# A change to a kernel

A Trainium2 kernel in raw Bass. Each change is traced through the code before it is run; then its result is given, and at the end why.

## The inputs

From the reference program:

~~~python
D_MODEL = 2048
BATCH = 1
SEQ = 256
DEPTH = 1
DEC_BATCH = 8
DEC_SEQ = 4
PAST_LEN = 2048
PAGE_SIZE = 128
N_HEADS = 8
HEAD_DIM = 128
ATTN_WIDTH = N_HEADS * HEAD_DIM
IDX_HEADS = 16
IDX_DIM = 64
TOPK_MAX = 256
CONV_WIDTH = D_MODEL // 2
CONV_K = 3
D_FF = 4 * D_MODEL
N_BUCKETS = 32
MAX_DISTANCE = 128
Q_BLOCK = 64
EPS = 1e-6
SPLITS = (ATTN_WIDTH, ATTN_WIDTH, ATTN_WIDTH,
          IDX_HEADS * IDX_DIM, IDX_DIM, IDX_HEADS,
          CONV_WIDTH, CONV_WIDTH, CONV_WIDTH,
          D_MODEL, D_MODEL)
N_IN = sum(SPLITS)
kernel_name = "hybrid_dsa_shortconv_gated_step"
_drawn_inputs = setup_inputs
def setup_inputs(seed: int = 0) -> dict:
    key = jax.random.key(seed)
    ks = jax.random.split(key, 20)
    n_pages = PAST_LEN // PAGE_SIZE
    n_pool = (DEC_BATCH * n_pages * 5) // 4
    nrm = lambda k, shape, scale: jax.random.normal(k, shape, jnp.float32) * scale
    page_table = jax.random.permutation(ks[0], n_pool)[:DEC_BATCH * n_pages].reshape(DEC_BATCH, n_pages).astype(jnp.int32)
    return {
        "x_prompt": nrm(ks[1], (BATCH, SEQ, D_MODEL), 1.0),
        "x_sample": nrm(ks[2], (DEC_BATCH, DEC_SEQ, D_MODEL), 1.0),
        "cache_k": nrm(ks[3], (DEPTH, n_pool, PAGE_SIZE, N_HEADS, HEAD_DIM), 1.0),
        "cache_v": nrm(ks[4], (DEPTH, n_pool, PAGE_SIZE, N_HEADS, HEAD_DIM), 1.0),
        "cache_kidx": nrm(ks[5], (DEPTH, n_pool, PAGE_SIZE, IDX_DIM), 1.0),
        "state_conv": nrm(ks[6], (DEPTH, DEC_BATCH, CONV_K - 1, CONV_WIDTH), 1.0),
        "page_table": page_table,
        "rel_bias": nrm(ks[7], (N_BUCKETS, N_HEADS), 0.1),
        "norm_mix_g": 1.0 + nrm(ks[8], (DEPTH, D_MODEL), 0.01),
        "w_in": nrm(ks[9], (DEPTH, D_MODEL, N_IN), D_MODEL ** -0.5),
        "conv_w": nrm(ks[10], (DEPTH, CONV_K, CONV_WIDTH), CONV_K ** -0.5),
        "w_pa": nrm(ks[11], (DEPTH, ATTN_WIDTH, D_MODEL), ATTN_WIDTH ** -0.5),
        "w_pb": nrm(ks[12], (DEPTH, CONV_WIDTH, D_MODEL), CONV_WIDTH ** -0.5),
        "w_o": nrm(ks[13], (DEPTH, D_MODEL, D_MODEL), D_MODEL ** -0.5),
        "norm_mlp_g": 1.0 + nrm(ks[14], (DEPTH, D_MODEL), 0.01),
        "w_mlp_in": nrm(ks[15], (DEPTH, D_MODEL, D_FF), D_MODEL ** -0.5),
        "w_mlp_out": nrm(ks[16], (DEPTH, D_FF, D_MODEL), D_FF ** -0.5),
        "norm_final_g": 1.0 + nrm(ks[17], (D_MODEL,), 0.01),
    }
def setup_inputs(seed=0):
    import zlib
    import numpy as np
    out = dict(_drawn_inputs(seed))
    spreads = {}
    factors = {'rel_bias': 42.596,
     'norm_mix_g': 3.937,
     'norm_mlp_g': 37.381,
     'norm_final_g': 31.854,
     'cache_k': 4.249,
     'cache_v': 4.803,
     'cache_kidx': 4.708}
    for name, (base, spread) in spreads.items():
        noise = np.random.default_rng([zlib.crc32(name.encode()), seed]).standard_normal(out[name].shape)
        drawn = base * np.exp(spread * noise) if base else spread * noise
        out[name] = __import__('jax').numpy.asarray(drawn.astype(out[name].dtype))
    for name, factor in factors.items():
        out[name] = (out[name] * factor).astype(out[name].dtype)
    return out
~~~

## The kernel

This version passes the check below. Parts that the changes do not touch are left out, as marked.

~~~python
from contextlib import ExitStack
import concourse.bass as bass
from concourse import mybir
ALU = mybir.AluOpType
ACT = mybir.ActivationFunctionType
F32 = mybir.dt.float32
I32 = mybir.dt.int32
F32R = mybir.dt.float32r
U32 = mybir.dt.uint32
AX_X = mybir.AxisListType.X
P = 128
D = 2048
KT = D // P
SEQ = 256
DB, DT = 8, 4
NS = DB * DT
TOK = SEQ + NS
H, HD = 8, 128
AW = H * HD
IH, ID = 16, 64
CW = 1024
CT = CW // P
DFF = 4 * D
PAST, PS = 2048, 128
NPG = PAST // PS
POOL = DB * NPG * 5 // 4
TOPK = 256
TOPP = 64
NB = 32
UNITS = TOPK // 4
NEG = -3.0e38
MARK = -3.3e38
CUT = -3.2e38
OFF = -1.0e30
EPS = 1e-6
QKS = float(HD) ** -0.5
BUCKET_LO = list(range(17)) + [19, 21, 24, 27, 31, 35, 40, 46, 52, 59, 67, 77, 87, 99, 113]
CK = 8
CN = 256
RING = 4
TW = 384
# ... lines 42 to 46 left out
NIN = GB0 + D
SEGS = [QI0, Q0, K0, V0, CX0, CC0, CB0]
CONST_P = [("ident", P), ("rs", 4 * P), ("rall", P), ("rnew", P), ("s32", NS), ("b4", P), ("ok4", 4),
           ("iota", NPG), ("tpos", 1), ("nd", DT)]
CONST_E = [("onehot", TW), ("amask", DB * P), ("causal", 3 * P), ("pgsel", P), ("r8", 1)]
def offsets(layout):
    at, out = 0, {}
    for name, n in layout:
        out[name] = (at, n)
        at += n
    return out, at
CP, CPW = offsets(CONST_P)
CE, CEW = offsets(CONST_E)
class Chain:
    def __init__(self, eng, sem):
        self.eng, self.sem, self.n, self.base = eng, sem, 0, None
    def __call__(self, ins):
        ins.then_inc(self.sem, 1)
        self.n += 1
        self.eng.wait_ge(self.sem, self.n if self.base is None else self.base + self.n)
    def enter(self, t, per):
        self.base, self.per, self.n0 = t * per, per, self.n
    def leave(self, times):
        assert self.n - self.n0 == self.per, (self.n - self.n0, self.per)
        self.n = self.n0 + self.per * times
        self.base = None
def build(nc, I, O):
    with ExitStack() as ctx:
        place = {}
        top = [-(-nc.sbuf_base // 64) * 64]
        def sb(name, shape, dt=F32, at=None):
            n = 4
            for d in shape[1:]:
                n *= d
            if at is None:
                at, top[0] = top[0], top[0] + -(-n // 32) * 32
            place[name] = at
            return nc.alloc_sbuf_tensor_at(name, shape, dt, offset=at)
        def view(t, a, shape, parts=P):
            n = 1
            for s in shape:
                n *= s
            v = t[0:parts, a:a + n]
            if len(shape) == 1:
                return v
            names = "abcd"[:len(shape)]
            return v.rearrange(f"p ({' '.join(names)}) -> p {' '.join(names)}", **dict(zip(names, shape)))
        wring = sb("wring", [P, RING, CK, CN])
        xT = sb("xT", [P, KT, TOK])
        hA = sb("hA", [P, KT, TOK])
        zB = sb("zB", [P, KT, TOK])
        G = sb("G", [P, 2 * KT * TOK])
# ... lines 99 to 102 left out
        qrep = sb("qrep", [P, AW])
# ... lines 104 to 118 left out
        rinv = sb("rinv", [P, TOK])
        gcol = sb("gcol", [P, 3 * KT + 3 * CT])
# ... lines 121 to 123 left out
        sp = sb("sp", [P, 2, H, NS])
# ... lines 125 to 135 left out
        ones = sb("ones", [P, P])
        eps = sb("eps", [P, 1])
        XH, XL = sb("XH", [P, KT, TOK], F32R, at=place["qT"]), sb("XL", [P, KT, TOK], F32R, at=place["uv"])
        YH, YL = sb("YH", [P, KT, TOK], F32R, at=place["hA"]), sb("YL", [P, KT, TOK], F32R, at=place["G"] + 4 * KT * TOK)
        WH = sb("WH", [P, 2, CK, CN], F32R, at=place["wring"] + 2 * 4 * CK * CN)
        WL = sb("WL", [P, 2, CK, CN], F32R, at=place["uv"] + 4 * KT * TOK)
        raw = [wring[:, i // 2, CK // 2 * (i % 2):CK // 2 * (i % 2) + CK // 2, :] for i in range(4)]
        VH = sb("VH", [P, 4, 2, CN], F32R, at=place["wring"] + 2 * 4 * CK * CN)
        VL = sb("VL", [P, 4, 2, CN], F32R, at=place["wring"] + 3 * 4 * CK * CN)
        hH, hL = sb("hH", [P, KT, TOK], F32R, at=place["xT"]), sb("hL", [P, KT, TOK], F32R, at=place["hA"])
        assert place["uv"] + 4 * KT * TOK + 4 * 2 * CK * CN <= place["vnrep"] + 4 * AW
        def flat(t):
            return t[:].rearrange("p a b -> p (a b)")
# ... lines 149 to 159 left out
        GA, GB = view(G, 0, [KT, TOK]), view(G, KT * TOK, [KT, TOK])
# ... lines 161 to 168 left out
        gN = kf[0:3 * KT + 3 * CT, CEW:CEW + P]
        hN = GA
        tr = view(zf, 0, [2, 2, TOK])
        sq = zB
        stN = kvf[0:2 * DB, 3 * AW:4 * AW]
        table = view(uv, 0, [4, TW])
        rl = view(uv, 0, [2, 512])
# ... lines 176 to 181 left out
        qswap = view(sp[:].rearrange("p a h n -> p (a h n)"), 0, [H, NS])
        uN = knrep[0:18, :]
        eq, eqp = sc[:, 0:1024].rearrange("p (u g) -> p u g", g=NPG), sc[:, 1024:2048].rearrange("p (u g) -> p u g", g=NPG)
        osb = qrep[:, 0:2 * P]
        smx, smt = lps[0][0:H, 0:P], lps[0][0:H, P:P + NS]
        def const(name, rows=P):
            where, t = (CP, cp) if name in CP else (CE, ce)
            a, n = where[name]
            return t[0:rows, a:a + n]
        PM = ctx.enter_context(nc.psum_tensor("PM", [P, 8, 512], F32))
        S = {n: ctx.enter_context(nc.semaphore(n)) for n in (
# ... lines 193 to 201 left out
            "sp_ready unit_summed o_copied ot_done ot_copied "
            "ul_ready ul_turned ul_copied u_out res_add relu_raw y_turned y_copied y_out "
            "ptT_in ptT_ready prow_sum prow_ready wh_ready wl_ready xh_ready xl_ready yh_ready yl_ready mix_sum dve_step "
            "ident_in y_moved x_saved x_back hh_ready hl_ready vh_ready vl_ready").split()}
        ld = [ctx.enter_context(nc.semaphore(f"weights_in{i}")) for i in range(RING)]
        ks = [ctx.enter_context(nc.semaphore(f"rows_in{i}")) for i in range(4)]
        pages_in = [ctx.enter_context(nc.semaphore(f"pages_in{i}")) for i in range(DB)]
        tabs = [ctx.enter_context(nc.semaphore(f"table_out{i}")) for i in range(4)]
        x_store = nc.dram_tensor("x_store", [P, KT * TOK], F32, kind="Internal").ap()
        scratch = nc.dram_tensor("bias_scratch", [H, P * (TW + 1)], F32, kind="Internal").ap()
        NPAIR = 4 * len(SEGS) + 16
        UNIT = 8
        C_MIX = UNIT * NPAIR
        C_WO = C_MIX + 16
        C_MLP = C_WO + 16
# ... lines 217 to 219 left out
            def load(out, name, pair, a, k, sem):
                src = I[name][bass.ds(pair, 1), :, a * CN:(a + k) * CN].rearrange("o p n -> p (o n)")
                eng.dma_start(out.rearrange("p k n -> p (k n)"), src).then_inc(sem, 16)
            def win(p, t=None):
                for i in range(4):
                    if t is not None:
                        eng.wait_ge(S["vl_ready"], t * UNIT + (UNIT * p + 2 * i - 6))
                    elif p:
                        eng.wait_ge(S["vl_ready"], UNIT * p + 2 * i - 6)
                    load(raw[i], "w_in", p if t is None else t + p, CK // 2 * i, CK // 2, ld[i])
# ... lines 230 to 234 left out
            def turn2(chunks, split):
                for i, (name, pair, a) in enumerate(chunks):
                    if split is None and i < 2:
                        eng.wait_ge(S["vl_ready"], C_MIX - 4 + 2 * i + 2)
                    elif split is None:
                        eng.wait_ge(S["wl_ready"], i - 1)
                    else:
                        eng.wait_ge(S["wl_ready"], split + i)
                    load(wring[:, i % 2], name, pair, a, CK, ld[i % 2])
            def mix_chunks(t):
                return [("w_pa" if i % 2 else "w_pb", t * 2 + i // 2, 0) for i in range(4)]
# ... lines 246 to 269 left out
        def _(pe):
            def bank(i, a=0, n=512, rows=P, r0=0):
                return PM[r0:r0 + rows, i, a:a + n]
            def transpose(out, in_):
                n = in_.shape[0]
                return pe.transpose(out, in_, cp[0:n, 0:n])
            def win_half(p, half, t=None):
                def at(scale, n):
                    return n if t is None else t * scale + n
# ... lines 279 to 293 left out
            def win_turns(p0, times, between=None):
                with pe.Fori(0, times) as t:
                    for i in range(4):
                        win_half(p0 + i // 2, i % 2, t)
                        if between:
                            between(t, i)
            def product3(i, split, b0, rhs, k0, first, last):
                pe.wait_ge(S["wl_ready"], split)
                rh, rl_ = rhs
                for o in range(2):
                    for k in range(CK):
                        wh, wl = (w[:, i % 2, k, o * P:o * P + P] for w in (WH, WL))
                        out = bank(b0 + o, 0, TOK)
                        pe.matmul(out, wh, rh[:, k0 + k, :], start=(first and k == 0), stop=False)
                        pe.matmul(out, wh, rl_[:, k0 + k, :], start=False, stop=False)
                        m = pe.matmul(out, wl, rh[:, k0 + k, :], start=False, stop=(last and k == CK - 1))
                m.then_inc(S["chunk_used"], 1)
            def wide(base, rhs, done, n0, before, m0, norm=None):
                def turn(t, first):
                    for i in range(4):
                        if first:
                            pe.wait_ge(before, m0 - 1 if i == 0 else m0)
                            if norm is not None and i < 2:
                                pe.wait_ge(S["xl_ready"], norm + 4 * (i + 1))
                        elif i % 2 == 0:
                            pe.wait_ge(done, t * 2 + (n0 + i // 2 - 1))
                        product3(i, t * 4 + (base - C_MIX + i + 1), 2 * (i // 2), rhs, CK * (i % 2), i % 2 == 0, i % 2 == 1)
                turn(0, True)
                with pe.Fori(1, 4) as t:
                    turn(t, False)
            def sum_squares(n, b):
                for k in range(KT):
                    pe.wait_ge(S["sq_ready"], KT * n + k + 1)
                    m = pe.matmul(bank(b, 0, TOK), ones[:], (sq if n else hA)[:, k, :], start=(k == 0), stop=(k == KT - 1))
                m.then_inc(S["sumsq"], 1)
            pe.wait_ge(S["ident_in"], 16)
            pe.wait_ge(S["x_in"], 48)
            for k in range(KT):
# ... lines 332 to 337 left out
            pe.wait_ge(S["gains_in"], 64)
            transpose(bank(0, 0, 3 * KT + 3 * CT), gN).then_inc(S["gains_turned"], 1)
            pe.wait_ge(S["consts_set"], 2)
            sum_squares(0, 1)
            pe.wait_ge(S["early_in"], 16)
            pe.wait_ge(S["ptT_ready"], 1)
            pe.matmul(bank(5, 0, DB), const("pgsel", NPG), ptTf[:], start=True, stop=True).then_inc(S["prow_sum"], 1)
            pe.wait_ge(S["rb_in"], 16)
            for h in range(H):
                if h >= 2:
                    pe.wait_ge(S["tab_copied"], h - 1)
                pe.matmul(bank(6 + h % 2, 0, TW), rb[:, h:h + 1].to_broadcast([NB, P]), const("onehot", NB),
                          start=True, stop=True).then_inc(S["tab_done"], 1)
            tok_tiles = ((0, P), (P, P), (SEQ, NS))
            pe.wait_ge(S["consts_in"], 16)
# ... lines 353 to 384 left out
            def turn_keys(b):
                pe.wait_ge(pages_in[b], 16)
                for c in range(2):
                    at = 2 * b + c
                    if at >= 3:
                        pe.wait_ge(S["kp_copied"], at - 2)
                    for g in range(4):
                        m = transpose(bank(4 + at % 3, g * P, P), rawk[b][:, 4 * c + g, :])
                    m.then_inc(S["kp_turned"], 1)
            def scores(b, c):
                at = 3 * b + c
                if at >= 2:
                    pe.wait_ge(S["sscore_relu"], at - 1)
                if c < 2:
                    pe.wait_ge(S["kp_copied"], 2 * b + 2)
                for e in range(2 if c < 2 else 1):
                    r = ID * e
                    rhs = kiP[r:r + ID, b % 2, 512 * c:512 * c + 512] if c < 2 else kiT[0:ID, SEQ + DT * b:SEQ + DT * b + DT]
                    m = pe.matmul(PM[r:r + ID, at % 2, 0:rhs.shape[1]], qs2[r:r + ID, b].rearrange("p h t -> p (h t)"), rhs,
                                  start=True, stop=True)
                m.then_inc(S["sscore_done"], 1)
            def combine(b, c):
                at = 3 * b + c
                pe.wait_ge(S["sscore_relu"], at + 1)
                if c < 2:
                    m = pe.matmul(bank(2 + c, 0, 512, 2 * NS), Wc[:, b, :], rl[:, at % 2, :], start=(b == 0), stop=(b == DB - 1))
                else:
                    m = pe.matmul(bank(7, 0, DT, NS), Wc[0:ID, b, 0:NS], rl[0:ID, at % 2, 0:DT], start=(b == 0), stop=(b == DB - 1))
                m.then_inc(S["scomb_done"], 1)
# ... lines 414 to 427 left out
            def next_bank():
                if nat[0] >= 4:
                    pe.wait_ge(S["nat_copied"], nat[0] - 3)
                nat[0] += 1
                return 4 + (nat[0] - 1) % 4
# ... lines 433 to 465 left out
            def prompt_logits(h):
                if h:
                    pe.wait_ge(S["plog_read"], h)
                pe.matmul(bank(4, 0, P), qT[:, h, 0:P], kT[:, h, 0:P], start=True, stop=True)
                pe.matmul(bank(4, P, SEQ), qT[:, h, P:SEQ], kT[:, h, 0:SEQ], start=True, stop=True).then_inc(S["plog_done"], 1)
            def prompt_turn(h):
                pe.wait_ge(S["pprob_ready"], h + 1)
                if h:
                    pe.wait_ge(S["pt_copied"], h)
                for i in range(3):
                    m = transpose(bank(5, i * P, P), lps[h % 2][:, i * P:i * P + P])
                m.then_inc(S["pt_turned"], 1)
            def prompt_out(h):
                pe.wait_ge(S["pt_copied"], h + 1)
                if h:
                    pe.wait_ge(S["po_copied"], h)
                pe.matmul(bank(6, 0, SEQ), Vp[:, 0, h * HD:h * HD + HD], pT[:, 0:SEQ], start=True, stop=False)
                pe.matmul(bank(6, P, P), Vp[:, 1, h * HD:h * HD + HD], pT[:, SEQ:3 * P], start=False, stop=True).then_inc(S["po_done"], 1)
# ... lines 484 to 493 left out
            def pairs(first, end):
                for p in range(first, end):
                    win_half(p, 0)
                    win_half(p, 1)
# ... lines 498 to 511 left out
            pe.wait_ge(S["lsum_ready"], 1)
            pe.matmul(bank(4, 0, H), const("b4"), small[:, 16:16 + H], start=True, stop=True).then_inc(S["lsum_wide"], 1)
            pe.wait_ge(S["ul_copied"], 2)
            def unit_sum(ring, rows, first=False):
                for h in range(H):
                    q, c = NS * (h % 4), h // 4 * HD
                    m = pe.matmul(PM[q:q + NS, 6, c:c + HD], sp[:, ring, h, :], rows[:, h * HD:h * HD + HD],
                                  start=(first and h < 4), stop=False, skip_group_check=True)
                m.then_inc(S["unit_summed"], 1)
            def v_units(t, i):
                for r in range(4):
                    pe.wait_ge(S["sp_ready"], t * 16 + (4 * i + r + 2))
                    pe.wait_ge(ks[r], t * 64 + 16 * (UNITS // 4 + i + 1))
                    unit_sum((1 + r) % 2, kv[:, r, :])
            pe.wait_ge(S["sp_ready"], 1)
            unit_sum(0, vnrep[:], True)
            win_turns(36, 4, v_units)
            pe.wait_ge(S["o_copied"], 1)
            for i in range(2):
                m = transpose(bank(4, i * P, P), osb[:, i * P:i * P + P])
            m.then_inc(S["ot_done"], 1)
            pe.wait_ge(S["ot_copied"], 1)
            pe.wait_ge(S["win_evac"], NPAIR)
            def mix_turn(t, first):
                for i in range(4):
                    if first and i < 2:
                        pe.wait_ge(S["xl_ready"], i + 1)
                    elif not first and i % 2 == 0:
                        pe.wait_ge(S["yl_ready"], t * 2 + (i // 2 - 1))
                    product3(i, t * 4 + (i + 1), 4 * (i // 2) + 2 * (i % 2), (XH, XL), CT * (i % 2), True, True)
            mix_turn(0, True)
            with pe.Fori(1, 4) as t:
                mix_turn(t, False)
            wide(C_WO, (YH, YL), S["res_add"], 0, S["yl_ready"], 8)
            sum_squares(1, 4)
            for f in range(DFF // D):
                wide(C_MLP + 32 * f, (XH, XL), S["yl_ready"], 8 * (f + 1), S["res_add"], 8 * (f + 1),
                     None if f else 2)
                wide(C_MLP + 32 * f + 16, (YH, YL), S["res_add"], 8 * (f + 1), S["yl_ready"], 8 * (f + 2))
            sum_squares(2, 4)
            n = 0
            for a, rows in tok_tiles:
                for quad in range(4):
                    if a == 0:
                        pe.wait_ge(S["h_ready"], 2 * KT + 4 * quad + 4)
                    if n >= 4:
                        pe.wait_ge(S["y_moved" if n % 2 else "y_copied"], (n - 4) // 2 + 1)
                    for i in range(4):
                        m = transpose(bank(n % 4, i * P, P, rows), hN[:, 4 * quad + i, a:a + rows])
# ... lines 561 to 563 left out
        def _(act):
            def bank(i, a=0, n=512, rows=P, r0=0):
                return PM[r0:r0 + rows, i, a:a + n]
            def copy(out, in_, **kw):
                return act.activation(out, in_, ACT.Copy, **kw)
            act.dma_start(cp[:, 0:P], I["const_p"][:, 0:P]).then_inc(S["ident_in"], 16)
# ... lines 570 to 578 left out
            act.dma_start(rbr[:].rearrange("p a b -> p (a b)"),
                          I["rel_bias"].rearrange("(o a) b -> o (a b)", o=1).to_broadcast([P, NB * H])).then_inc(S["rbr_in"], 16)
            for t in range(DT):
                act.dma_start(pti[t:NS:DT, :], I["page_table"]).then_inc(S["pt_in"], 16)
            def square_pair(w, first):
                act.wait_ge(S["res_add"], first + w + 1)
                for k in (2 * w, 2 * w + 1):
                    act.activation(sq[:, k, :], xT[:, k, :], ACT.Square).then_inc(S["sq_ready"], 1)
            def root(n, b):
                act.wait_ge(S["sumsq"], n + 1)
                if n:
                    act.wait_ge(S["h_ready"], KT * n)
                act.activation(rinv[:], bank(b, 0, TOK), ACT.Sqrt, bias=eps[:, 0:1], scale=1.0 / D).then_inc(S["rms_ready"], 1)
            for k in range(KT):
                act.wait_ge(S["x_copied"], k + 1)
                act.activation(hA[:, k, :], xT[:, k, :], ACT.Square).then_inc(S["sq_ready"], 1)
            act.wait_ge(S["gains_turned"], 1)
            copy(gcol[:], bank(0, 0, 3 * KT + 3 * CT)).then_inc(S["gains_copied"], 1)
            act.wait_ge(S["consts_set"], 2)
            act.dma_start(x_store, xT[:].rearrange("p k n -> p (k n)")).then_inc(S["x_saved"], 16)
            root(0, 1)
            split = [0]
            def highs(end):
                for u in range(split[0], min(end, C_MIX)):
                    act.wait_ge(ld[u // 2 % 4], 16 * (u // 8 + 1))
                    if u >= 4:
                        act.wait_ge(S["chunk_used"], u - 3)
                    copy(VH[:, u % 4], raw[u // 2 % 4][:, 2 * (u % 2):2 * (u % 2) + 2, :]).then_inc(S["vh_ready"], 1)
                split[0] = max(split[0], min(end, C_MIX))
# ... lines 608 to 635 left out
            def evac(p, out, func=ACT.Copy):
                highs(UNIT * p + 12)
                act.wait_ge(S["chunk_used"], UNIT * p + UNIT)
                act.activation(out, PM[:, 2 * (p % 2):2 * (p % 2) + 2, 0:TOK], func).then_inc(S["win_evac"], 1)
# ... lines 640 to 674 left out
            def nat(n, out, in_):
                act.wait_ge(S["nat_done"], n + 1)
                copy(out, in_).then_inc(S["nat_copied"], 1)
# ... lines 678 to 699 left out
            def prompt_turned(h):
                act.wait_ge(S["pt_turned"], h + 1)
                if h:
                    act.wait_ge(S["po_done"], h)
                copy(pT[:], bank(5, 0, 3 * P)).then_inc(S["pt_copied"], 1)
            def prompt_copied(h):
                act.wait_ge(S["po_done"], h + 1)
                copy(zB[:, h, 0:SEQ], bank(6, 0, SEQ)).then_inc(S["po_copied"], 1)
# ... lines 708 to 722 left out
            def gate(p):
                g = GA if p < 36 else GB
                evac(p, g[:, 2 * (p % 36 % 28):2 * (p % 36 % 28) + 2, :], ACT.Sigmoid)
# ... lines 726 to 743 left out
            def high(c):
                n = c - C_MIX
                act.wait_ge(ld[n % 2], 16 * (NPAIR + n // 2 + 1))
                act.wait_ge(S["chunk_used"], c - 1)
                copy(WH[:, n % 2], wring[:, n % 2]).then_inc(S["wh_ready"], 1)
            def high_pair(c):
                if c < C_MLP + 32 * (DFF // D):
                    high(c)
                    high(c + 1)
            act.wait_ge(S["chunk_used"], C_MIX)
            high_pair(C_MIX)
            act.wait_ge(S["unit_summed"], UNITS + 1)
            copy(osb, bank(6, 0, 2 * P)).then_inc(S["o_copied"], 1)
            act.wait_ge(S["ot_done"], 1)
            copy(zB[:, 0:H, SEQ:TOK], bank(4, 0, H * NS).rearrange("p (h n) -> p h n", h=H)).then_inc(S["ot_copied"], 1)
            act.wait_ge(S["ot_copied"], 1)
            act.activation(XH[:, CT:KT, :], zB[:, 0:H, :], ACT.Copy).then_inc(S["xh_ready"], 1)
            for n in range(8):
                high_pair(C_MIX + 2 * n + 2)
                act.wait_ge(S["mix_sum"], n + 1)
                copy(YH[:, 2 * n:2 * n + 2, :], GA[:, 2 * n:2 * n + 2, :]).then_inc(S["yh_ready"], 1)
            for w in range(8):
                high_pair(C_WO + 2 * w + 2)
                if w:
                    square_pair(w - 1, 0)
            square_pair(7, 0)
            root(1, 4)
            for k in range(0, KT, 2):
                act.wait_ge(S["h_ready"], KT + k + 2)
                copy(XH[:, k:k + 2, :], hN[:, k:k + 2, :]).then_inc(S["xh_ready"], 1)
            for f in range(DFF // D):
                for w in range(8):
                    n = 8 * f + w
                    high_pair(C_MLP + 32 * f + 2 * w + 2)
                    act.wait_ge(S["chunk_used"], C_MLP + 32 * f + 2 * w + 2)
                    if n >= 2:
                        act.wait_ge(S["yl_ready"], 8 + n - 1)
                    act.activation(tr[:, w % 2], PM[:, 2 * (w % 2):2 * (w % 2) + 2, 0:TOK], ACT.Relu).then_inc(S["relu_raw"], 1)
                    act.wait_ge(S["relu_raw"], n + 1)
                    act.activation(YH[:, 2 * w:2 * w + 2, :], tr[:, w % 2], ACT.Square).then_inc(S["yh_ready"], 1)
                for w in range(8):
                    high_pair(C_MLP + 32 * f + 16 + 2 * w + 2)
                    if w and f == DFF // D - 1:
                        square_pair(w - 1, 32)
            square_pair(7, 32)
            root(2, 4)
            for n in range(1, 12, 2):
                rows = P if n < 8 else NS
                dst = ynat[:, n // 4, 512 * (n % 4):512 * (n % 4) + 512] if n < 8 else ysam[:, 512 * (n % 4):512 * (n % 4) + 512]
                act.wait_ge(S["y_turned"], n + 1)
                copy(dst, bank(n % 4, rows=rows)).then_inc(S["y_moved"], 1)
            act.wait_ge(S["kin_out"], 32)
            act.wait_ge(S["kv_out"], 32)
        @block.vector
        def _(dve):
            step = Chain(dve, S["dve_step"])
            def bank(i, a=0, n=512, rows=P, r0=0):
                return PM[r0:r0 + rows, i, a:a + n]
            dve.memset(ones[:], 1.0).then_inc(S["consts_set"], 1)
            dve.memset(eps[:], EPS).then_inc(S["consts_set"], 1)
            for k in range(KT):
                dve.wait_ge(S["x_turned"], k + 1)
                dve.tensor_copy(xT[:, k, :], bank(k % 8, 0, TOK)).then_inc(S["x_copied"], 1)
            def normalise(n):
                dve.wait_ge(S["rms_ready"], n + 1)
                step(dve.tensor_scalar(var, bank(1 if n == 0 else 4, 0, TOK), -0.5 / D, -0.5 * EPS, ALU.mult, ALU.add))
                step(dve.reciprocal(rinv[:], rinv[:]))
                step(dve.tensor_tensor(var, var, rinv[:], ALU.mult))
                step(dve.tensor_tensor(var, var, rinv[:], ALU.mult))
                step(dve.scalar_tensor_tensor(out=rinv[:], in0=var, scalar=1.5, in1=rinv[:], op0=ALU.add, op1=ALU.mult))
                if n == 0:
                    dve.wait_ge(S["gains_copied"], 1)
                for k in range(KT):
                    dve.scalar_tensor_tensor(out=(hN if n else hA)[:, k, :], in0=xT[:, k, :], scalar=gcol[:, KT * n + k:KT * n + k + 1],
                                             in1=rinv[:], op0=ALU.mult, op1=ALU.mult).then_inc(S["h_ready"], 1)
                    if n == 1 and k % 2 and k > 1:
                        norm_low(k - 3)
                if n == 1:
                    norm_low(KT - 2)
            def norm_low(k):
                dve.wait_ge(S["xh_ready"], 2 + k // 2 + 1)
                dve.tensor_tensor(XL[:, k:k + 2, :], hN[:, k:k + 2, :], XH[:, k:k + 2, :], ALU.subtract).then_inc(S["xl_ready"], 1)
            dve.wait_ge(S["ptT_in"], 16)
            dve.tensor_copy(ptTf[:], ptT[:]).then_inc(S["ptT_ready"], 1)
            dve.wait_ge(S["x_copied"], KT)
            normalise(0)
            dve.wait_ge(S["early_in"], 16)
            dve.wait_ge(S["prow_sum"], 1)
            dve.tensor_scalar(prow[:], bank(5, 0, DB), 8.0, const("r8")[:, 0:1], ALU.mult, ALU.add).then_inc(S["prow_ready"], 1)
            dve.wait_ge(S["h_ready"], KT)
            step(dve.memset(mask2[:], 0.0))
            dve.wait_ge(S["kiwi_done"], 1)
            for k in range(KT):
                dve.wait_ge(S["hh_ready"], k + 1)
                dve.tensor_tensor(hL[:, k, :], hA[:, k, :], hH[:, k, :], ALU.subtract).then_inc(S["hl_ready"], 1)
# ... lines 839 to 963 left out
            def unit_low(u, t=None):
                dve.wait_ge(S["vh_ready"], u + 1 if t is None else t * 8 + (u + 1))
                r = raw[u // 2 % 4][:, 2 * (u % 2):2 * (u % 2) + 2, :]
                dve.tensor_tensor(VL[:, u % 4], r, VH[:, u % 4], ALU.subtract).then_inc(S["vl_ready"], 1)
# ... lines 968 to 1007 left out
            def spread(ring, col):
                dve.tensor_tensor(sp[:, ring], const("s32").unsqueeze(1).to_broadcast([P, H, NS]), col, ALU.mult).then_inc(S["sp_ready"], 1)
# ... lines 1010 to 1012 left out
            dve.tensor_tensor(XL[:, 0:CT, :], zB[:, CT:KT, :], XH[:, 0:CT, :], ALU.subtract).then_inc(S["xl_ready"], 1)
            def spread_turn(n, t=None):
                for v in range(4 * n, 4 * n + 4):
                    at = v if t is None else t * 8 + v
                    if v < UNITS - 4:
                        unit_low(U0 + 68 + v, t)
                    if v or t is not None:
                        dve.wait_ge(S["unit_summed"], at)
                    spread((1 + v) % 2, lg[:, bass.ds(at, 1), :].rearrange("p a h -> p (a h)").unsqueeze(2).to_broadcast([P, H, NS]))
# ... lines 1022 to 1027 left out
            def low(i, n):
                dve.wait_ge(S["wh_ready"], n)
                dve.tensor_tensor(WL[:, i % 2], wring[:, i % 2], WH[:, i % 2], ALU.subtract).then_inc(S["wl_ready"], 1)
# ... lines 1031 to 1035 left out
            dve.tensor_tensor(XL[:, CT:KT, :], zB[:, 0:H, :], XH[:, CT:KT, :], ALU.subtract).then_inc(S["xl_ready"], 1)
# ... lines 1037 to 1046 left out
                    dve.tensor_tensor(ga, ga, gb, ALU.add).then_inc(S["mix_sum"], 1)
                    dve.wait_ge(S["yh_ready"], t * 2 + (n + 1))
                    yh, yl = (g[:, bass.ds(t * 4 + 2 * n, 2), :] for g in (YH, YL))
                    dve.tensor_tensor(yl, ga, yh, ALU.subtract).then_inc(S["yl_ready"], 1)
                step.leave(4)
            def residual(base, last=False):
                def pair(t, i, ahead=True):
                    if ahead:
                        for j in range(2):
                            low(j, t * 4 + (base - C_MIX + 2 * i + j + 3))
                    dve.wait_ge(S["chunk_used"], t * 4 + (base + 2 * i + 2))
                    x2 = xT[:, bass.ds(t * 4 + 2 * i, 2), :]
                    dve.tensor_tensor(x2, x2, PM[:, 2 * i:2 * i + 2, 0:TOK], ALU.add).then_inc(S["res_add"], 1)
                with dve.Fori(0, 3 if last else 4) as t:
                    for i in range(2):
                        pair(t, i)
                if last:
                    pair(3, 0)
                    pair(3, 1, False)
            dve.wait_ge(S["x_back"], 16)
            residual(C_WO)
            dve.wait_ge(S["res_add"], 8)
            normalise(1)
            for f in range(DFF // D):
                base = C_MLP + 32 * f
                with dve.Fori(0, 4) as t:
                    step.enter(t, 2)
                    for i in range(2):
                        for j in range(2):
                            low(j, t * 4 + (base - C_MIX + 2 * i + j + 3))
                        dve.wait_ge(S["yh_ready"], t * 2 + (8 * (f + 1) + i + 1))
                        step(dve.tensor_tensor(tr[:, i], tr[:, i], tr[:, i], ALU.mult))
                        yh, yl = (g[:, bass.ds(t * 4 + 2 * i, 2), :] for g in (YH, YL))
                        dve.tensor_tensor(yl, tr[:, i], yh, ALU.subtract).then_inc(S["yl_ready"], 1)
                    step.leave(4)
                dve.wait_ge(S["res_add"], 8 * (f + 1))
                residual(base + 16, f == DFF // D - 1)
            dve.wait_ge(S["res_add"], 40)
            normalise(2)
            for n in range(0, 12, 2):
                rows = P if n < 8 else NS
                dst = ynat[:, n // 4, 512 * (n % 4):512 * (n % 4) + 512] if n < 8 else ysam[:, 512 * (n % 4):512 * (n % 4) + 512]
                dve.wait_ge(S["y_turned"], n + 1)
                dve.tensor_copy(dst, bank(n % 4, rows=rows)).then_inc(S["y_copied"], 1)
        @block.gpsimd
        def _(pool):
# ... lines 1093 to 1097 left out
            def lows(n):
                for u in range(done[0], n):
                    pool.wait_ge(S["vh_ready"], u + 1)
                    r = raw[u // 2 % 4][:, 2 * (u % 2):2 * (u % 2) + 2, :]
                    pool.tensor_tensor(VL[:, u % 4], r, VH[:, u % 4], ALU.subtract).then_inc(S["vl_ready"], 1)
                done[0] = max(n, done[0])
# ... lines 1104 to 1110 left out
            for n in range(2 * UNITS):
                src, u = ("cache_k", n) if n < UNITS else ("cache_v", n - UNITS)
                if 4 <= n < UNITS + 4:
                    pool.wait_ge(S["unit_read"], n - 3)
                elif n >= UNITS + 4:
                    pool.wait_ge(S["unit_summed"], u - 2)
                pool.indirect_dma_start(out=kv[:, n % 4, :], out_offset=None, in_=I[src],
                                        in_offset=bass.IndirectOffsetOnAxis(ap=offs[:, u:u + 1], axis=0)).then_inc(ks[n % 4], 16)
                if n < UNITS:
                    lows(UNIT * 20 + n + 1)
                elif n == UNITS + 3:
                    lows(UNIT * 36 + 4)
def constants():
    import numpy as np
    f = np.float32
    p, n32 = np.arange(P), np.arange(NS)
    c = {}
    c["ident"] = np.eye(P)
    rs = np.zeros((P, 4, P))
    for s in range(4):
        rs[:NS, s] = (p[None, :] == 4 * n32[:, None] + s)
    c["rs"] = rs.reshape(P, -1)
    c["rall"] = rs.sum(1)
    rnew = np.zeros((P, P))
    rnew[:NS] = (n32[:, None] // 4 == p[None, :] // 16) & (n32[:, None] % 4 == p[None, :] % 4)
    c["rnew"] = rnew
    c["s32"] = (p[:, None] // 4 == n32[None, :])
    c["b4"] = (p[:, None] // 4 == p[None, :] // 4)
    ok = np.zeros((P, 4))
    ok[:NS] = np.arange(4)[None, :] <= (n32 % 4)[:, None]
    c["ok4"] = ok
    c["iota"] = np.broadcast_to(np.arange(NPG), (P, NPG))
    c["tpos"] = (PAST + (p // 4) % 4)[:, None]
    c["nd"] = (np.maximum((p // 4) % 4 - p % 4, 0)[:, None] == np.arange(DT)[None, :])
    far = np.maximum(SEQ - 1 - np.arange(TW), 0)
    lo = np.array(BUCKET_LO)
    bucket = (far[None, :] >= lo[:, None]).sum(0) - 1
    oh = np.zeros((P, TW))
    oh[:NB] = bucket[None, :] == np.arange(NB)[:, None]
    c["onehot"] = oh
    am = np.zeros((P, DB, 2, IH, DT))
    for e in range(2):
        for b in range(DB):
            for t in range(DT):
                am[NS * e + DT * b + t, b, e, :, t] = 1
    c["amask"] = am.reshape(P, -1)
    pg = np.zeros((P, P))
    pg[:NPG] = np.arange(NPG)[:, None] == p[None, :] // 8
    c["pgsel"] = pg
    c["r8"] = (p % 8)[:, None]
    k = np.arange(SEQ)
    c["causal"] = np.concatenate([p[:, None] >= p[None, :], P + p[:, None] >= k[None, :]], 1)
    pack = lambda lay: np.ascontiguousarray(np.concatenate([np.asarray(c[n], f) for n, _ in lay], 1))
    return pack(CONST_P), pack(CONST_E)
_SHAPES = {"x_prompt": (SEQ, D), "x_sample": (NS, D), "cache_k": (POOL * PS, AW), "cache_v": (POOL * PS, AW),
# ... lines 1166 to 1169 left out
_OUTS = [("y_prompt", (SEQ, D), (1, SEQ, D)), ("y_sample", (NS, D), (DB, DT, D)),
# ... lines 1171 to 1174 left out
def in_tiles(w):
    rows, cols = w.shape
    kt = min(rows // P, KT)
    t = w.reshape(rows // (kt * P), kt, P, cols // CN, CN).transpose(0, 3, 2, 1, 4)
    return t.reshape(-1, P, kt * CN)
def kernel(**inputs):
# ... lines 1181 to 1195 left out
    for name, a in arrays.items():
        I[name] = nc.dram_tensor(name, a.shape, mybir.dt.from_np(a.dtype), kind="ExternalInput").ap()
    O = {name: nc.dram_tensor("out_" + name, shape, F32, kind="ExternalOutput").ap() for name, shape, _ in _OUTS}
# ... lines 1199 to 1202 left out
~~~

## The check

Each version is built for the chip and then run in the instruction-level simulator with its race detector on. The run must end, and the outputs must be finite and agree with the reference within bounds. A version can fail by a data race, a semaphore race, a deadlock, NaN or inf, wrong values, a read of memory that it has not written, or a refusal by the build. The simulator fills memory that was never written with NaN and refuses most reads of bytes that still belong to an earlier tile.

## Change 1, to the kernel above

~~~diff
--- before.py
+++ after.py
@@ -169,7 +169,7 @@
         gN = kf[0:3 * KT + 3 * CT, CEW:CEW + P]
         hN = GA
         tr = view(zf, 0, [2, 2, TOK])
-        sq = zB
+        sq2, sacc = zB[:, 4:6, :], zB[:, 6:8, :]
         stN = kvf[0:2 * DB, 3 * AW:4 * AW]
         table = view(uv, 0, [4, TW])
         rl = view(uv, 0, [2, 512])
@@ -202,7 +202,7 @@
             "sp_ready unit_summed o_copied ot_done ot_copied "
             "ul_ready ul_turned ul_copied u_out res_add relu_raw y_turned y_copied y_out "
             "ptT_in ptT_ready prow_sum prow_ready wh_ready wl_ready xh_ready xl_ready yh_ready yl_ready mix_sum dve_step "
-            "ident_in y_moved x_saved x_back hh_ready hl_ready vh_ready vl_ready").split()}
+            "sq_sum sq_clear ident_in y_moved x_saved x_back hh_ready hl_ready vh_ready vl_ready").split()}
         ld = [ctx.enter_context(nc.semaphore(f"weights_in{i}")) for i in range(RING)]
         ks = [ctx.enter_context(nc.semaphore(f"rows_in{i}")) for i in range(4)]
         pages_in = [ctx.enter_context(nc.semaphore(f"pages_in{i}")) for i in range(DB)]
@@ -309,8 +309,10 @@
                         m = pe.matmul(out, wl, rh[:, k0 + k, :], start=False, stop=(last and k == CK - 1))
                 m.then_inc(S["chunk_used"], 1)
             def wide(base, rhs, done, n0, before, m0, norm=None):
-                def turn(t, first):
+                def turn(t, first, sums=False):
                     for i in range(4):
+                        if sums and i == 2:
+                            sum_parts(1)
                         if first:
                             pe.wait_ge(before, m0 - 1 if i == 0 else m0)
                             if norm is not None and i < 2:
@@ -318,13 +320,18 @@
                         elif i % 2 == 0:
                             pe.wait_ge(done, t * 2 + (n0 + i // 2 - 1))
                         product3(i, t * 4 + (base - C_MIX + i + 1), 2 * (i // 2), rhs, CK * (i % 2), i % 2 == 0, i % 2 == 1)
-                turn(0, True)
+                turn(0, True, norm is not None)
                 with pe.Fori(1, 4) as t:
                     turn(t, False)
-            def sum_squares(n, b):
+            def sum_squares():
                 for k in range(KT):
-                    pe.wait_ge(S["sq_ready"], KT * n + k + 1)
-                    m = pe.matmul(bank(b, 0, TOK), ones[:], (sq if n else hA)[:, k, :], start=(k == 0), stop=(k == KT - 1))
+                    pe.wait_ge(S["sq_ready"], k + 1)
+                    m = pe.matmul(bank(1, 0, TOK), ones[:], hA[:, k, :], start=(k == 0), stop=(k == KT - 1))
+                m.then_inc(S["sumsq"], 1)
+            def sum_parts(n):
+                pe.wait_ge(S["sq_sum"], 8 * n)
+                for j in range(2):
+                    m = pe.matmul(bank(4, 0, TOK), ones[:], sacc[:, j, :], start=(j == 0), stop=(j == 1))
                 m.then_inc(S["sumsq"], 1)
             pe.wait_ge(S["ident_in"], 16)
             pe.wait_ge(S["x_in"], 48)
@@ -338,7 +345,7 @@
             pe.wait_ge(S["gains_in"], 64)
             transpose(bank(0, 0, 3 * KT + 3 * CT), gN).then_inc(S["gains_turned"], 1)
             pe.wait_ge(S["consts_set"], 2)
-            sum_squares(0, 1)
+            sum_squares()
             pe.wait_ge(S["early_in"], 16)
             pe.wait_ge(S["ptT_ready"], 1)
             pe.matmul(bank(5, 0, DB), const("pgsel", NPG), ptTf[:], start=True, stop=True).then_inc(S["prow_sum"], 1)
@@ -543,17 +550,16 @@
             with pe.Fori(1, 4) as t:
                 mix_turn(t, False)
             wide(C_WO, (YH, YL), S["res_add"], 0, S["yl_ready"], 8)
-            sum_squares(1, 4)
             for f in range(DFF // D):
                 wide(C_MLP + 32 * f, (XH, XL), S["yl_ready"], 8 * (f + 1), S["res_add"], 8 * (f + 1),
                      None if f else 2)
                 wide(C_MLP + 32 * f + 16, (YH, YL), S["res_add"], 8 * (f + 1), S["yl_ready"], 8 * (f + 2))
-            sum_squares(2, 4)
+            sum_parts(2)
             n = 0
             for a, rows in tok_tiles:
                 for quad in range(4):
                     if a == 0:
-                        pe.wait_ge(S["h_ready"], 2 * KT + 4 * quad + 4)
+                        pe.wait_ge(S["h_ready"], KT + 4 * quad + 4)
                     if n >= 4:
                         pe.wait_ge(S["y_moved" if n % 2 else "y_copied"], (n - 4) // 2 + 1)
                     for i in range(4):
@@ -580,14 +586,13 @@
                           I["rel_bias"].rearrange("(o a) b -> o (a b)", o=1).to_broadcast([P, NB * H])).then_inc(S["rbr_in"], 16)
             for t in range(DT):
                 act.dma_start(pti[t:NS:DT, :], I["page_table"]).then_inc(S["pt_in"], 16)
-            def square_pair(w, first):
-                act.wait_ge(S["res_add"], first + w + 1)
+            def gain_pair(w):
+                act.wait_ge(S["res_add"], w + 1)
                 for k in (2 * w, 2 * w + 1):
-                    act.activation(sq[:, k, :], xT[:, k, :], ACT.Square).then_inc(S["sq_ready"], 1)
+                    m = copy(XH[:, k, :], xT[:, k, :], scale=gcol[:, KT + k:KT + k + 1])
+                m.then_inc(S["xh_ready"], 1)
             def root(n, b):
                 act.wait_ge(S["sumsq"], n + 1)
-                if n:
-                    act.wait_ge(S["h_ready"], KT * n)
                 act.activation(rinv[:], bank(b, 0, TOK), ACT.Sqrt, bias=eps[:, 0:1], scale=1.0 / D).then_inc(S["rms_ready"], 1)
             for k in range(KT):
                 act.wait_ge(S["x_copied"], k + 1)
@@ -765,27 +770,18 @@
             for w in range(8):
                 high_pair(C_WO + 2 * w + 2)
                 if w:
-                    square_pair(w - 1, 0)
-            square_pair(7, 0)
-            root(1, 4)
-            for k in range(0, KT, 2):
-                act.wait_ge(S["h_ready"], KT + k + 2)
-                copy(XH[:, k:k + 2, :], hN[:, k:k + 2, :]).then_inc(S["xh_ready"], 1)
+                    gain_pair(w - 1)
+            gain_pair(7)
             for f in range(DFF // D):
                 for w in range(8):
                     n = 8 * f + w
                     high_pair(C_MLP + 32 * f + 2 * w + 2)
-                    act.wait_ge(S["chunk_used"], C_MLP + 32 * f + 2 * w + 2)
-                    if n >= 2:
-                        act.wait_ge(S["yl_ready"], 8 + n - 1)
-                    act.activation(tr[:, w % 2], PM[:, 2 * (w % 2):2 * (w % 2) + 2, 0:TOK], ACT.Relu).then_inc(S["relu_raw"], 1)
+                    if n == 0:
+                        root(1, 4)
                     act.wait_ge(S["relu_raw"], n + 1)
                     act.activation(YH[:, 2 * w:2 * w + 2, :], tr[:, w % 2], ACT.Square).then_inc(S["yh_ready"], 1)
                 for w in range(8):
                     high_pair(C_MLP + 32 * f + 16 + 2 * w + 2)
-                    if w and f == DFF // D - 1:
-                        square_pair(w - 1, 32)
-            square_pair(7, 32)
             root(2, 4)
             for n in range(1, 12, 2):
                 rows = P if n < 8 else NS
@@ -804,25 +800,26 @@
             for k in range(KT):
                 dve.wait_ge(S["x_turned"], k + 1)
                 dve.tensor_copy(xT[:, k, :], bank(k % 8, 0, TOK)).then_inc(S["x_copied"], 1)
-            def normalise(n):
+            def inverse(n):
                 dve.wait_ge(S["rms_ready"], n + 1)
                 step(dve.tensor_scalar(var, bank(1 if n == 0 else 4, 0, TOK), -0.5 / D, -0.5 * EPS, ALU.mult, ALU.add))
                 step(dve.reciprocal(rinv[:], rinv[:]))
                 step(dve.tensor_tensor(var, var, rinv[:], ALU.mult))
                 step(dve.tensor_tensor(var, var, rinv[:], ALU.mult))
                 step(dve.scalar_tensor_tensor(out=rinv[:], in0=var, scalar=1.5, in1=rinv[:], op0=ALU.add, op1=ALU.mult))
+            def normalise(n):
+                inverse(n)
                 if n == 0:
                     dve.wait_ge(S["gains_copied"], 1)
                 for k in range(KT):
                     dve.scalar_tensor_tensor(out=(hN if n else hA)[:, k, :], in0=xT[:, k, :], scalar=gcol[:, KT * n + k:KT * n + k + 1],
                                              in1=rinv[:], op0=ALU.mult, op1=ALU.mult).then_inc(S["h_ready"], 1)
-                    if n == 1 and k % 2 and k > 1:
-                        norm_low(k - 3)
-                if n == 1:
-                    norm_low(KT - 2)
-            def norm_low(k):
-                dve.wait_ge(S["xh_ready"], 2 + k // 2 + 1)
-                dve.tensor_tensor(XL[:, k:k + 2, :], hN[:, k:k + 2, :], XH[:, k:k + 2, :], ALU.subtract).then_inc(S["xl_ready"], 1)
+            def gain_low(w):
+                dve.wait_ge(S["xh_ready"], 2 + w + 1)
+                for k in (2 * w, 2 * w + 1):
+                    m = dve.scalar_tensor_tensor(out=XL[:, k, :], in0=xT[:, k, :], scalar=gcol[:, KT + k:KT + k + 1],
+                                                 in1=XH[:, k, :], op0=ALU.mult, op1=ALU.subtract)
+                m.then_inc(S["xl_ready"], 1)
             dve.wait_ge(S["ptT_in"], 16)
             dve.tensor_copy(ptTf[:], ptT[:]).then_inc(S["ptT_ready"], 1)
             dve.wait_ge(S["x_copied"], KT)
@@ -1064,21 +1061,40 @@
                     pair(3, 0)
                     pair(3, 1, False)
             dve.wait_ge(S["x_back"], 16)
-            residual(C_WO)
-            dve.wait_ge(S["res_add"], 8)
-            normalise(1)
+            for w in range(8):
+                for j in range(2):
+                    low(j, 2 * w + (C_WO - C_MIX + j + 3))
+                dve.wait_ge(S["chunk_used"], C_WO + 2 * w + 2)
+                x2 = xT[:, 2 * w:2 * w + 2, :]
+                dve.tensor_tensor(x2, x2, PM[:, 2 * (w % 2):2 * (w % 2) + 2, 0:TOK], ALU.add).then_inc(S["res_add"], 1)
+                if w:
+                    gain_low(w - 1)
+            gain_low(7)
             for f in range(DFF // D):
                 base = C_MLP + 32 * f
-                with dve.Fori(0, 4) as t:
+                def relu_pair(t, i):
+                    for j in range(2):
+                        low(j, t * 4 + (base - C_MIX + 2 * i + j + 3))
+                    dve.wait_ge(S["chunk_used"], t * 4 + (base + 2 * i + 2))
+                    if f == 0 and i == 0 and t is first:
+                        inverse(1)
+                    dve.scalar_tensor_tensor(out=tr[:, i], in0=PM[:, 2 * i:2 * i + 2, 0:TOK], scalar=0.0,
+                                             in1=rinv[:].unsqueeze(1).to_broadcast([P, 2, TOK]),
+                                             op0=ALU.max, op1=ALU.mult).then_inc(S["relu_raw"], 1)
+                    dve.wait_ge(S["yh_ready"], t * 2 + (8 * (f + 1) + i + 1))
+                    step(dve.tensor_tensor(tr[:, i], tr[:, i], tr[:, i], ALU.mult))
+                    yh, yl = (g[:, bass.ds(t * 4 + 2 * i, 2), :] for g in (YH, YL))
+                    dve.tensor_tensor(yl, tr[:, i], yh, ALU.subtract).then_inc(S["yl_ready"], 1)
+                first = 0
+                if f == 0:
+                    for i in range(2):
+                        relu_pair(0, i)
+                with dve.Fori(1 if f == 0 else 0, 4) as t:
+                    first = None
                     step.enter(t, 2)
                     for i in range(2):
-                        for j in range(2):
-                            low(j, t * 4 + (base - C_MIX + 2 * i + j + 3))
-                        dve.wait_ge(S["yh_ready"], t * 2 + (8 * (f + 1) + i + 1))
-                        step(dve.tensor_tensor(tr[:, i], tr[:, i], tr[:, i], ALU.mult))
-                        yh, yl = (g[:, bass.ds(t * 4 + 2 * i, 2), :] for g in (YH, YL))
-                        dve.tensor_tensor(yl, tr[:, i], yh, ALU.subtract).then_inc(S["yl_ready"], 1)
-                    step.leave(4)
+                        relu_pair(t, i)
+                    step.leave(4 if f else 3)
                 dve.wait_ge(S["res_add"], 8 * (f + 1))
                 residual(base + 16, f == DFF // D - 1)
             dve.wait_ge(S["res_add"], 40)
@@ -1120,6 +1136,22 @@
                     lows(UNIT * 20 + n + 1)
                 elif n == UNITS + 3:
                     lows(UNIT * 36 + 4)
+            def square_pairs(before, n0):
+                for w in range(8):
+                    pool.wait_ge(S["res_add"], before + w + 1)
+                    x2 = xT[:, 2 * w:2 * w + 2, :]
+                    out = sq2 if w else sacc
+                    pool.tensor_tensor(out, x2, x2, ALU.mult).then_inc(S["sq_clear"], 1)
+                    pool.wait_ge(S["sq_clear"], n0 + w + 1)
+                    if w:
+                        m = pool.tensor_tensor(sacc, sacc, sq2, ALU.add)
+                    else:
+                        m = pool.memset(sq2[:, 0, 0:1], 0.0)
+                    m.then_inc(S["sq_sum"], 1)
+                    pool.wait_ge(S["sq_sum"], n0 + w + 1)
+            square_pairs(0, 0)
+            pool.wait_ge(S["sumsq"], 2)
+            square_pairs(32, 8)
 def constants():
     import numpy as np
     f = np.float32
~~~

### Trace

1. Hunks in order.
- `sq` becomes `sq2` = zB 4:6 and `sacc` = zB 6:8.
- Semaphores `sq_sum` and `sq_clear` are added.
- PE: `wide` calls `sum_parts(1)` at i == 2 of the first turn when `norm` is given. `sum_squares` serves only the first norm. `sum_parts` writes bank 4. The final h_ready wait drops from 2*KT to KT.
- ACT: `gain_pair` replaces `square_pair`, `root` loses its h_ready wait, and the Relu moves to DVE.
- DVE: `inverse` is split out of `normalise`, `gain_low` replaces `norm_low`, the w_o residual is unrolled, and `relu_pair` has its first trip of f = 0 peeled before `Fori(1, 4)`.
- Pool: `square_pairs` runs twice.

2. zB split. `tr` is `view(zf, 0, [2, 2, TOK])`, four TOK columns. If `zf` is the flat zB (its definition is left out), `tr` is zB 0:4, disjoint from 4:8. Old readers of zB 4:8 are the XH and XL fills. Pool's first write follows `res_add` >= 1, issued by DVE after its own zB reads and after chunk_used C_WO+2, which follows the xl_ready waits. That order closes it.

3. Pool sums. For w = 0 the square goes to `sacc`, sq_clear becomes 1, the wait is 1, the memset raises sq_sum to 1, and the wait is 1. For w = 1 the square goes to `sq2`, sq_clear is 2, the add raises sq_sum to 2. For w = 7 both reach 8. The second run has n0 = 8 and ends at 16, matching `8 * n` for n = 2. `sacc` is rewritten only after `pool.wait_ge(S["sumsq"], 2)`, so PE has finished with it. The Trainium skill's GPSIMD page warns that consecutive Pool instructions are not a barrier between cores; here every dependent instruction has a semaphore wait. All operands are in SBUF.

4. res_add. w_o gives 8 and the four MLP blocks give 32, total 40. `square_pairs(32, 8)` waits 33 to 40, the last block. Can DVE rewrite xT while Pool reads it the first time? The next write needs later chunk_used values, which PE reaches only after `sum_parts(1)` waits sq_sum 8. Closed.

5. gain_pair and gain_low. xh_ready is 2 after the mix fills. Pair w raises it to 3 + w, and `gain_low` waits `2 + w + 1`. xl_ready goes from 2 to 10; PE waits 2 + 4 = 6 for k 0..7 and 10 for k 8..15. XH's previous readers on PE, the mix products, end before chunk_used C_WO+2, which precedes res_add 1. DVE's read of xT comes after ACT waited for the matching res_add, so that read is ordered too.

6. The unrolled w_o loop. `low` arguments are 2w + 16 + j + 3: 19, 20 for w = 0, and 33, 34 for w = 7. Chunks C_MLP and C_MLP+1 need split 33 and 34. Banks alternate 0:2 and 2:4. This agrees with `residual`.

7. Is there a cycle around `inverse(1)`? ACT does `high_pair(C_MLP + 2)`, needing chunk_used C_MLP+1 and C_MLP+2, before `root(1, 4)`. PE delivers these from wl_ready 33 and 34, then runs `sum_parts(1)`, waiting only on Pool, and raises sumsq to 2. DVE in `relu_pair(0, 0)` does low 35 and 36 (wh_ready supplied by that same high_pair), waits chunk_used C_MLP+2, then rms_ready 2. No cycle. `t is first` is 0 is 0, true in the peeled call; within the loop `first` is None, so inverse is not traced again. Where `var` lies is left out, so its aliasing cannot be settled.

8. relu_pair(0, 0) continues. Its scalar_tensor_tensor has one PSUM input and an SBUF broadcast, within the one-PSUM-tensor limit of the Trainium skill's PSUM page. relu_raw becomes 1, ACT squares into YH, yh_ready becomes 9, and DVE waits 0 + 8 + 0 + 1 = 9. Then `step(...)` runs with `base` None: the count is absolute and met. relu_pair(0, 1) is alike, with yh_ready 10. PE at t = 1, i = 0 waits yl_ready 2 + 8 - 1 = 9, so banks 0 and 1 are free.

9. Chain in the loop. Is the wait still right when the loop starts at 1? `enter(t, 2)` sets `self.base, self.per, self.n0 = t * per, per, self.n`. The call increments `n` and waits `self.base + self.n`. Let the semaphore and `n` both be N after the peeled part. Whether Fori yields the real index is settled by PE: under `pe.Fori(1, 4)`, `mix_turn` uses `t * 4 + (i + 1)` after turn 0, so t is 1, 2, 3.

10. First loop trip, t = 1, i = 0. The square of `tr` does `then_inc(self.sem, 1)`, so dve_step becomes N + 1. The wait is 1 * 2 + (N + 1) = N + 3. The two missing increments would have come from a trip t = 0 inside this loop, but the peeled pairs' steps are already in N because they ran with base None. The second increment of this trip is issued by DVE itself after the wait. `dve_step` is used by this Chain alone in the printed code; its only printed increment is inside `__call__`. DVE therefore waits for ever.

11. What hangs with it? PE needs yl_ready 11 for its trip t = 2; ACT, after squaring pair 2, soon needs relu_raw beyond what DVE has issued. Pool waits for res_add 33. None can raise dve_step. `leave(3)` sets n to N + 6 and its assert compares 2 with 2, so the builder's own check says nothing. For f >= 1 the loop starts at 0 and would be right, but it is never reached.

12. Remaining places. The final `h_ready` wait of KT + 4*quad + 4 fits a total of 2*KT. `root(2, 4)` overwrites rinv only after sumsq 3, hence after res_add 40 and all relu reads. Algebraically, scaling max(., 0) by the positive rinv before squaring equals normalising first.

13. Weighing. The wait in `Chain.__call__` at t = 1 asks for N + 3 when only N + 1 can exist, on every schedule. No certain earlier fault was found; `var` stays unseen. The forecast is a hang of DVE in the f = 0 relu loop, first trip after the peeled one.

Verdict before the run: it deadlocks (chance of passing: 3 in 100).

### Result

The version deadlocked.

~~~text
DeadlockException: Deadlock detected!
simulate(): machine quiescent with 8 timeline(s) still parked — deadlock:
  Core 0: DVE waits for an instruction of its own.
  The program has branches, so an instruction said to be still to come may never run.
  Core 0: DVE is stuck at I-14407 (FusedRegOps, just before kernel.py:1087): dve_step (Sem195) is 370 and must be >= 372. DVE I-12584 (TensorTensor, kernel.py:1085) adds 1 on each pass of its loop, and DVE is stuck in that loop at I-14407; 12 more instructions would add to it.
  Core 0: PE is stuck at I-14360 (FusedRegOps, just before kernel.py:307): yl_ready (Sem193) is 10 and must be >= 11. DVE I-12588 (TensorTensor, kernel.py:1087) would add 1, but comes 1 instruction after I-14407, where DVE is stuck; 7 more instructions would add to it.
  Core 0: SP is stuck at I-14313 (FusedRegOps, just before kernel.py:222): wl_ready (Sem189) is 40 and must be >= 41. DVE I-12570 (TensorTensor, kernel.py:1027) adds 1 on each pass of its loop, and DVE is stuck in that loop at I-14407; 33 more instructions would add to it.
  Core 0: ACT is stuck at I-10596 (Activation, kernel.py:782): relu_raw (Sem180) is 3 and must be >= 4. DVE I-12578 (TensorScalarPtr, kernel.py:1081) adds 1 on each pass of its loop, and DVE is stuck in that loop at I-14407; 7 more instructions would add to it.
  Core 0: PL is stuck at I-14242 (TensorTensor, kernel.py:1144): res_add (Sem179) is 8 and must be >= 33. DVE I-12648 (TensorTensor, kernel
~~~

## Trying a fix

Steps 9 to 11 found this: dve_step stands at 370, which is N + 1, while the first trip at t = 1 asks for 372, N + 3. The loop's start must be taken off the base; all five printed parked engines follow DVE. The message's tail is cut.

~~~diff
--- before.py
+++ after.py
@@ -65,5 +65,6 @@
         self.n += 1
         self.eng.wait_ge(self.sem, self.n if self.base is None else self.base + self.n)
-    def enter(self, t, per):
+    def enter(self, t, per, start=0):
+        self.n -= start * per
         self.base, self.per, self.n0 = t * per, per, self.n
     def leave(self, times):
@@ -1092,8 +1093,8 @@
                 with dve.Fori(1 if f == 0 else 0, 4) as t:
                     first = None
-                    step.enter(t, 2)
+                    step.enter(t, 2, 0 if f else 1)
                     for i in range(2):
                         relu_pair(t, i)
-                    step.leave(4 if f else 3)
+                    step.leave(4)
                 dve.wait_ge(S["res_add"], 8 * (f + 1))
                 residual(base + 16, f == DFF // D - 1)
~~~

With n lowered by 2 before `n0` is taken, the trips t = 1, 2, 3 wait for N + 1 to N + 6, and `leave(4)` ends at N - 2 + 8 = N + 6, the real count. Loops that start at 0 are unchanged. What remains is what the hang could hide: the second Pool pass, the last norm, and the place of `var`, which is not printed and is now written while XL is live. The printed orders hold, so a pass is likely. Chance of passing: 80 in 100.

The patched version passed the check.

The pass confirms that the second Pool run and the last norm, which the hang kept out of reach, hold in the simulator, and so does the place of `var`; the patched version was not run on a chip. The patch cures the fault: it corrects the target, drops no wait, and gives up no part of the change. The cause's "all five printed parked engines follow DVE" counts DVE itself: four follow it.

## Why change 1 failed

Inside a loop, `Chain.__call__` waits for `self.base + self.n`, with the base set to `t * per`. That is right only if `n` leaves out the increments of every trip before `t`. In the passing kernel `Fori(0, 4)` around `step.enter(t, 2)` guaranteed it. The kernel would hang on a chip too (not run): the debugging page of the Trainium skill lists unsatisfiable semaphore waits as a cause of hangs.

The trace in hindsight. The forecast was right, and step 10 decided it; N is 369. Step 11's value for PE recounts as 2 * 2 + (8 + 0 - 1) = 11. Steps 2 and 7 rest on the left-out definitions of `zf` and `var`, and both say so. The first result settles that `inverse(1)` made no cycle, since DVE got past it into the loop. That run never reached the second Pool run or the final normalisation; the patched version ran both and passed.

To carry over. When the first trip of a loop is peeled and a counter waits for `t * per` plus a running count, compute the first in-loop wait with real numbers, checking that the peeled increments are counted once and not in both terms.
